# A change to a kernel

A Trainium2 kernel in Tile. Each change is traced through the code before it is run; then its result is given, and at the end why.

## The inputs

From the reference program:

~~~python
D_MODEL = 2048
BATCH = 1
SEQ = 256
DEPTH = 1
HEAD_DIM = 128
MOBA_HEADS = 8
MOBA_BLOCK = 256
MOBA_TOPK = 3
MOBA_Q_CHUNK = 32
SB_HEADS = 8
SB_Q_BLOCK = 128
POOL_WINDOWS = (2, 4, 8, 16)
POOL_GROUPS = len(POOL_WINDOWS)
POOL_GROUP = 256
POOL_WIDTH = POOL_GROUP * POOL_GROUPS
MOBA_WIDTH = MOBA_HEADS * HEAD_DIM
SB_WIDTH = SB_HEADS * HEAD_DIM
N_BRANCH = 3
IN_WIDTH = 3 * MOBA_WIDTH + POOL_WIDTH + 3 * SB_WIDTH + N_BRANCH * D_MODEL
D_FF = -(-8 * D_MODEL // (3 * 256)) * 256
REL_BUCKETS = 32
REL_MAX_EXACT = 16
REL_MAX_DIST = 2048
EPS = 1e-6
NEG = -1e30
kernel_name = "hybrid_moba_pool_stickbreak_block"
_drawn_inputs = setup_inputs
def setup_inputs(seed: int = 0) -> dict:
    key = jax.random.key(seed)
    ks = jax.random.split(key, 16)
    nrm = lambda k, shape, fan: jax.random.normal(k, shape, jnp.float32) * (fan ** -0.5)
    return {
        "x": jax.random.normal(ks[0], (BATCH, SEQ, D_MODEL), jnp.float32),
        "norm_mix": 1.0 + 0.02 * jax.random.normal(ks[1], (DEPTH, D_MODEL), jnp.float32),
        "norm_ffn": 1.0 + 0.02 * jax.random.normal(ks[2], (DEPTH, D_MODEL), jnp.float32),
        "w_in": nrm(ks[3], (DEPTH, D_MODEL, IN_WIDTH), D_MODEL),
        "w_pool": nrm(ks[4], (DEPTH, POOL_GROUPS, POOL_GROUP, POOL_GROUP), POOL_GROUP),
        "pool_scale": 1.0 + 0.02 * jax.random.normal(ks[5], (DEPTH, POOL_WIDTH), jnp.float32),
        "w_br_a": nrm(ks[6], (DEPTH, MOBA_WIDTH, D_MODEL), MOBA_WIDTH),
        "w_br_b": nrm(ks[7], (DEPTH, POOL_WIDTH, D_MODEL), POOL_WIDTH),
        "w_br_c": nrm(ks[8], (DEPTH, SB_WIDTH, D_MODEL), SB_WIDTH),
        "w_out": nrm(ks[9], (DEPTH, D_MODEL, D_MODEL), D_MODEL),
        "w_gate": nrm(ks[10], (DEPTH, D_MODEL, D_FF), D_MODEL),
        "w_up": nrm(ks[11], (DEPTH, D_MODEL, D_FF), D_MODEL),
        "w_down": nrm(ks[12], (DEPTH, D_FF, D_MODEL), D_FF),
        "rel_bias": 0.5 * jax.random.normal(ks[13], (MOBA_HEADS, REL_BUCKETS), jnp.float32),
        "norm_final": 1.0 + 0.02 * jax.random.normal(ks[14], (D_MODEL,), jnp.float32),
    }
def setup_inputs(seed=0):
    import zlib
    import numpy as np
    out = dict(_drawn_inputs(seed))
    spreads = {}
    factors = {'norm_mix': 4.138, 'norm_ffn': 12.543, 'pool_scale': 6.064, 'norm_final': 7.749}
    for name, (base, spread) in spreads.items():
        noise = np.random.default_rng([zlib.crc32(name.encode()), seed]).standard_normal(out[name].shape)
        drawn = base * np.exp(spread * noise) if base else spread * noise
        out[name] = __import__('jax').numpy.asarray(drawn.astype(out[name].dtype))
    for name, factor in factors.items():
        out[name] = (out[name] * factor).astype(out[name].dtype)
    return out
~~~

## The kernel

This version passes the check below. Lines that stand in the diff are not repeated here, as marked.

~~~python
from contextlib import ExitStack
import numpy as np
import concourse.bass as bass
import concourse.tile as tile
from concourse import mybir
from concourse._compat import with_exitstack
from concourse.masks import make_identity
F32 = mybir.dt.float32
F32R = mybir.dt.float32r
AF = mybir.ActivationFunctionType
OP = mybir.AluOpType
AX = mybir.AxisListType
P = 128
D_MODEL = 2048
SEQ = 256
HEAD_DIM = 128
HEADS = 8
WIDTH = HEADS * HEAD_DIM
POOL_WINDOWS = (2, 4, 8, 16)
POOL_GROUP = 256
D_FF = 5632
REL_BUCKETS = 32
REL_MAX_EXACT = 16
REL_MAX_DIST = 2048
EPS = 1e-6
NEG = -1e30
NT = SEQ // P
KT = D_MODEL // P
CH = 512
PARTS = ((0, 6), (6, 11))
def bucket_spans():
    n = np.arange(SEQ)
    nf = np.maximum(n, 1).astype(np.float32)
    large = REL_MAX_EXACT + (
        np.log(nf / REL_MAX_EXACT) / np.float32(np.log(REL_MAX_DIST / REL_MAX_EXACT))
        * (REL_BUCKETS - REL_MAX_EXACT)
    ).astype(np.int32)
    b = np.where(n < REL_MAX_EXACT, n, np.minimum(large, REL_BUCKETS - 1))
    return [(int(v), int(n[b == v].min()), int(n[b == v].max())) for v in np.unique(b)]
@with_exitstack
def trunk(ctx: ExitStack, tc: tile.TileContext, x, norm_mix, norm_ffn, w_in, w_pool, pool_scale,
          w_br_a, w_br_b, w_br_c, w_out, w_gate, w_up, w_down, rel_bias, norm_final, out):
    nc = tc.nc
    x, out = x[0], out[0]
    w_in, w_pool, w_out = w_in[0], w_pool[0], w_out[0]
    w_br = (w_br_a[0], w_br_b[0], w_br_c[0])
# ... lines 47 to 56 stand in the diff
        return f"{s}_{uid[0]}"
# ... lines 58 to 68 stand in the diff
            nc.vector.tensor_tensor(lo, src, f32(hi), OP.subtract)
# ... lines 70 to 79 stand in the diff
    nc.scalar.dma_start(nrows[32:40], pool_scale[0].rearrange("(k p) -> k p", p=P))
    rel = const.tile([HEADS, REL_BUCKETS], F32, name="rel")
    nc.scalar.dma_start(rel, rel_bias)
# ... lines 83 to 187 stand in the diff
            nc.gpsimd.tensor_copy(ext[:, SEQ - 1 - hi:SEQ - lo],
                                  rel[:, b:b + 1].to_broadcast([HEADS, hi - lo + 1]))
        ext_d = dram.tile([HEADS, 384], F32, name="ext_d")
        nc.gpsimd.dma_start(ext_d, ext)
        flipped = slot([HEADS, SEQ])
        nc.gpsimd.dma_start(flipped, bass.AP(tensor=ext_d.tensor, offset=ext_d.offset,
                                             ap=[[1, P], [384, HEADS], [1, SEQ]]))
        swap = const.tile([P, P], F32, name="swap")
# ... lines 196 to 292 stand in the diff
            for many, n in ((first, P + 16), (then, P)):
                b = bands[:, at:at + n]
                at += n
                nc.gpsimd.memset(b, 1.0 / w)
                if many is first:
                    for s in range(w - 1):
                        nc.gpsimd.memset(b[:, s:s + 1], 1.0 / (s + 1))
                nc.gpsimd.affine_select(out=b, in_=b, pattern=[[1, n]], base=0, channel_multiplier=-1,
                                        compare_op=OP.is_ge, fill=0.0)
                nc.gpsimd.affine_select(out=b, in_=b, pattern=[[-1, n]], base=w - 1, channel_multiplier=1,
# ... lines 303 to 318 stand in the diff
                nc.tensor.matmul(ps[:, i, :P + 16], u[:, 0, s], first[c2], start=True, stop=False,
                                 skip_group_check=True)
# ... lines 321 to 330 stand in the diff
                                     start=k == 0, stop=k == 1)
# ... lines 332 to 420 stand in the diff
def kernel(**inputs):
    import concourse.bacc as bacc
    from concourse.bass_utils import run_bass_kernel_spmd
    nc = bacc.Bacc("TRN2", target_bir_lowering=False, num_devices=1)
    arrays, args = {}, []
    for n in _INS:
        a = np.ascontiguousarray(inputs[n])
        arrays[f"in_{n}_dram"] = a
        args.append(nc.dram_tensor(f"in_{n}_dram", a.shape, mybir.dt.from_np(a.dtype), kind="ExternalInput").ap())
    for i, (shape, dtype) in enumerate(_OUTS):
        dt = mybir.dt.from_np(np.dtype(dtype))
        args.append(nc.dram_tensor(f"out_{i}_dram", shape, dt, kind="ExternalOutput").ap())
    with tile.TileContext(nc) as tc:
        trunk(tc, *args)
    r = run_bass_kernel_spmd(nc, [arrays], core_ids=[0])
    return r.results[0]["out_0_dram"]
~~~

## The check

Each version is built for the chip and then run in the instruction-level simulator with its race detector on. The run must end, and the outputs must be finite and agree with the reference within bounds. A version can fail by a data race, a semaphore race, a deadlock, NaN or inf, wrong values, a read of memory that it has not written, or a refusal by the build. The simulator fills memory that was never written with NaN and refuses most reads of bytes that still belong to an earlier tile. Tile gives a tile its slot at its first write; tiles of one tag take their slots in the order in which the code first writes them, while other ready work may be reordered; a deadlock over slots is found when the kernel is built.

## Change 1, to the kernel above

~~~diff
--- before.py
+++ after.py
@@ -47,10 +47,11 @@
     w_gate, w_up, w_down = w_gate[0], w_up[0], w_down[0]
     const = ctx.enter_context(tc.tile_pool(name="const", bufs=1))
     slots = ctx.enter_context(tc.tile_pool(name="slots", bufs=14))
-    wpool = ctx.enter_context(tc.tile_pool(name="wpool", bufs=3))
+    wpool = ctx.enter_context(tc.tile_pool(name="wpool", bufs=4))
     work = ctx.enter_context(tc.tile_pool(name="work", bufs=2))
     psum = ctx.enter_context(tc.tile_pool(name="psum", bufs=4, space=bass.MemoryType.PSUM))
     dram = ctx.enter_context(tc.tile_pool(name="dram", bufs=1, space=bass.MemoryType.DRAM))
+    ctx.enter_context(tc.manual_schedule())
     uid = [0]
     def name(s):
         uid[0] += 1
@@ -58,11 +59,19 @@
     def slot(shape, dt=F32):
         return slots.tile([P] + shape, dt, tag="slot", name=name("slot"))
     def wk():
-        return work.tile([P, CH], F32, tag="wk", name=name("wk"), bufs=5)
+        return work.tile([P, CH], F32, tag="wk", name=name("wk"), bufs=7)
+    def t3():
+        return work.tile([P, 768], F32, tag="t3", name=name("t3"), bufs=4)
     def bank(tag, bufs):
         return psum.tile([P, CH], F32, tag=tag, name=name(tag), bufs=bufs)
+    def tp():
+        return bank("tp", 2)
     def f32(ap):
         return ap.bitcast(F32)
+    def cols(n):
+        return slice(n * CH, (n + 1) * CH)
+    def toks(t):
+        return slice(t * P, (t + 1) * P)
     def split(hi, lo, src, scale=None):
         if scale is None:
             nc.scalar.activation(hi, src, AF.Copy)
@@ -70,10 +79,19 @@
         else:
             nc.scalar.activation(hi, src, AF.Copy, scale=scale)
             nc.vector.scalar_tensor_tensor(lo, src, scale, f32(hi), OP.mult, OP.subtract)
+    def branch():
+        return slot([HEADS, SEQ], F32R), slot([HEADS, SEQ], F32R)
+    class Halves:
+        def __init__(self, n=KT):
+            self.hi = [slot([8, SEQ], F32R) for _ in range(n // 8)]
+            self.lo = [slot([8, SEQ], F32R) for _ in range(n // 8)]
+        def __call__(self, kt):
+            return self.hi[kt // 8][:, kt % 8, :], self.lo[kt // 8][:, kt % 8, :]
     xt = [slot([D_MODEL]) for _ in range(NT)]
-    for c in range(4):
+    def load_x(c):
         for t in range(NT):
-            nc.sync.dma_start(xt[t][:, c * CH:(c + 1) * CH], x[t * P:(t + 1) * P, c * CH:(c + 1) * CH])
+            nc.sync.dma_start(xt[t][:, cols(c)], x[toks(t), cols(c)])
+    load_x(0)
     nrows = const.tile([40, P], F32, name="nrows")
     nc.scalar.dma_start(nrows[0:16], norm_mix[0].rearrange("(k p) -> k p", p=P))
     nc.scalar.dma_start(nrows[16:32], norm_ffn[0].rearrange("(k p) -> k p", p=P))
@@ -83,105 +101,173 @@
     ident = const.tile([P, P], F32, name="ident")
     make_identity(nc, ident)
     ncols = const.tile([P, 40], F32, name="ncols")
-    pt = bank("tp", 2)
+    pt = tp()
     nc.tensor.transpose(pt[:, :40], nrows, ident[:40, :40])
     nc.vector.tensor_copy(ncols, pt[:, :40])
-    eps_t = const.tile([P, 1], F32, name="eps_t")
-    nc.vector.memset(eps_t, EPS)
-    def rstd_of(ss, n, tag):
-        a = const.tile([P, 6], F32, name=name(tag))
-        if n > 1:
-            nc.vector.tensor_reduce(a[:, 0:1], ss, AX.X, OP.add)
-            ss = a[:, 0:1]
-        nc.vector.tensor_scalar(a[:, 1:2], ss, 1.0 / D_MODEL, EPS, OP.mult, OP.add)
-        nc.scalar.activation(a[:, 2:3], a[:, 1:2], AF.Sqrt)
-        nc.vector.reciprocal(a[:, 3:4], a[:, 2:3])
-        r = a[:, 3:4]
-        nc.vector.scalar_tensor_tensor(a[:, 4:5], r, r, a[:, 1:2], OP.mult, OP.mult)
-        nc.vector.tensor_scalar(a[:, 4:5], a[:, 4:5], -0.5, 1.5, OP.mult, OP.add)
-        nc.vector.tensor_mul(a[:, 5:6], r, a[:, 4:5])
-        return a[:, 5:6]
-    def transposed(dst_hi, dst_lo, srcs, scale=None):
-        pt = bank("tp", 2)
+    def rstd_of(a):
+        nc.vector.tensor_reduce(a[:, 4:5], a[:, 0:4], AX.X, OP.add)
+        nc.vector.tensor_scalar(a[:, 5:6], a[:, 4:5], 1.0 / D_MODEL, EPS, OP.mult, OP.add)
+        nc.scalar.activation(a[:, 6:7], a[:, 5:6], AF.Sqrt)
+        r = a[:, 7:8]
+        nc.vector.reciprocal(r, a[:, 6:7])
+        nc.vector.scalar_tensor_tensor(a[:, 8:9], r, r, a[:, 5:6], OP.mult, OP.mult)
+        nc.vector.tensor_scalar(a[:, 8:9], a[:, 8:9], -0.5, 1.5, OP.mult, OP.add)
+        nc.vector.tensor_mul(a[:, 9:10], r, a[:, 8:9])
+    def stat(tag):
+        return [const.tile([P, 10], F32, name=name(tag)) for _ in range(NT)]
+    def square_sum(dst, src):
+        nc.scalar.activation(wk(), src, AF.Square, accum_out=dst)
+    def transposed(dst, srcs, scale=None):
+        pt = tp()
         for t in range(NT):
-            nc.tensor.transpose(pt[:, t * P:(t + 1) * P], srcs[t], ident)
-        split(dst_hi, dst_lo, pt[:, :SEQ], scale)
-    class Halves:
-        def __init__(self, n=KT):
-            self.hi = [slot([8, SEQ], F32R) for _ in range(n // 8)]
-            self.lo = [slot([8, SEQ], F32R) for _ in range(n // 8)]
-        def at(self, kt):
-            return self.hi[kt // 8][:, kt % 8, :], self.lo[kt // 8][:, kt % 8, :]
+            nc.tensor.transpose(pt[:, toks(t)], srcs[t], ident)
+        split(*dst, pt[:, :SEQ], scale)
+    st1, st2, st3 = stat("st1"), stat("st2"), stat("st3")
+    rstd1 = [st1[t][:, 9:10] for t in range(NT)]
+    rstd2 = [st2[t][:, 9:10] for t in range(NT)]
+    rstd3 = [st3[t][:, 9:10] for t in range(NT)]
+    qscale = [const.tile([P, 1], F32, name=name("qs")) for _ in range(NT)]
     xT = Halves()
-    for kt in range(KT):
-        hi, lo = xT.at(kt)
-        transposed(hi, lo, [xt[t][:, kt * P:(kt + 1) * P] for t in range(NT)], ncols[:, kt:kt + 1])
-    rstd1, qscale = [], []
-    for t in range(NT):
-        ss = const.tile([P, 1], F32, name=name("ss"))
-        junk = slot([D_MODEL])
-        nc.scalar.activation(junk, xt[t], AF.Square, accum_out=ss)
-        rstd1.append(rstd_of(ss, 1, "rstd1"))
-        qs = const.tile([P, 1], F32, name=name("qs"))
-        nc.vector.tensor_scalar(qs, rstd1[t], HEAD_DIM ** -0.5, None, OP.mult)
-        qscale.append(qs)
-    def project(lhs, kts, w, row0, col0):
-        acc = [bank("acc", 4) for _ in range(NT)]
-        n = len(kts)
-        quads = [(i, min(4, n - i)) for i in range(0, n, 4)]
-        for i, m in quads:
-            raw = wpool.tile([P, 4, CH], F32, tag="raw", name=name("raw"), bufs=3)
-            src = w[row0 + i * P:row0 + (i + m) * P, col0:col0 + CH]
-            nc.sync.dma_start(raw[:, :m, :], src.rearrange("(j p) c -> p j c", p=P))
-            for h in range(0, m, 2):
-                k = min(2, m - h)
-                whi = wpool.tile([P, 2, CH], F32R, tag="whi", name=name("whi"), bufs=4)
-                wlo = wpool.tile([P, 2, CH], F32R, tag="wlo", name=name("wlo"), bufs=4)
-                split(whi[:, :k, :], wlo[:, :k, :], raw[:, h:h + k, :])
-                for j in range(k):
-                    hi, lo = lhs(kts[i + h + j])
-                    for t in range(NT):
-                        s = slice(t * P, (t + 1) * P)
-                        nc.tensor.matmul(acc[t], hi[:, s], whi[:, j, :], start=i + h + j == 0, stop=False)
-                        nc.tensor.matmul(acc[t], lo[:, s], whi[:, j, :], start=False, stop=False)
-                for j in range(k):
-                    hi, lo = lhs(kts[i + h + j])
-                    for t in range(NT):
-                        s = slice(t * P, (t + 1) * P)
-                        nc.tensor.matmul(acc[t], hi[:, s], wlo[:, j, :], start=False,
-                                         stop=i + h + j == n - 1)
-        return acc
-    def proj_in(col):
-        return project(xT.at, range(KT), w_in, 0, col)
-    def tokens_to_T(dst, acc, scales, c):
-        for t in range(NT):
-            y = wk()
-            nc.scalar.activation(y, acc[t], AF.Copy, scale=scales[t])
-            pt = bank("tp", 2)
-            for j in range(4):
-                nc.tensor.transpose(pt[:, j * P:(j + 1) * P], y[:, j * P:(j + 1) * P], ident)
-            nc.vector.tensor_copy(dst[:, 4 * c:4 * c + 4, t * P:(t + 1) * P],
-                                  pt.rearrange("p (h s) -> p h s", h=4))
-    def qkv(base):
-        qT, kT, v = slot([HEADS, SEQ]), slot([HEADS, SEQ]), slot([NT, WIDTH])
-        for c in range(2):
-            tokens_to_T(qT, proj_in(base + c * CH), qscale, c)
-        for c in range(2):
-            tokens_to_T(kT, proj_in(base + WIDTH + c * CH), rstd1, c)
-        for c in range(2):
-            acc = proj_in(base + 2 * WIDTH + c * CH)
-            for t in range(NT):
-                nc.scalar.activation(v[:, t, c * CH:(c + 1) * CH], acc[t], AF.Copy, scale=rstd1[t])
-        return qT, kT, v
+    def prepare_x(kt):
+        transposed(xT(kt), [xt[t][:, kt * P:(kt + 1) * P] for t in range(NT)], ncols[:, kt:kt + 1])
+    side = []
+    clock = [0]
+    def beside(gen, after=1, lag=2):
+        side.append([clock[0] + after, lag, gen])
+    def step_side():
+        for e in side:
+            if e[0] <= clock[0]:
+                side.remove(e)
+                try:
+                    next(e[2])
+                    e[0] = clock[0] + e[1]
+                    side.append(e)
+                except StopIteration:
+                    pass
+                return True
+        return False
+    def finish_side():
+        while side:
+            clock[0] += 1
+            step_side()
+    class Group:
+        def __init__(self, lhs, kts, w, row0, col0, after, before=None, whole=None, staggered=False):
+            self.lhs, self.kts, self.w, self.row0, self.col0 = lhs, list(kts), w, row0, col0
+            self.after, self.before, self.staggered = after, before, staggered
+            self.raw, self.cut = {}, {}
+    def fetch(g, i, parts=1):
+        if i % 4:
+            return
+        m = 4
+        raw = wpool.tile([P, m, CH], F32, tag="raw", name=name("raw"), bufs=3)
+        r = g.row0 + i * P
+        for p in range(parts):
+            k = m // parts
+            src = g.w[r + p * k * P:r + (p + 1) * k * P, g.col0:g.col0 + CH]
+            nc.sync.dma_start(raw[:, p * k:(p + 1) * k, :], src.rearrange("(j p) c -> p j c", p=P))
+        g.raw[i], g.raw[i + 2] = raw[:, 0:2, :], raw[:, 2:4, :]
+    def cut(g, i):
+        whi = wpool.tile([P, 2, CH], F32R, tag="whi", name=name("whi"))
+        wlo = wpool.tile([P, 2, CH], F32R, tag="wlo", name=name("wlo"))
+        split(whi, wlo, g.raw.pop(i))
+        g.cut[i] = whi, wlo
+    def multiply(g, i, ts=range(NT)):
+        whi, wlo = g.cut[i]
+        n = len(g.kts)
+        if i == 0 and 0 in ts:
+            g.acc = [bank("acc", 4) for _ in range(NT)]
+        lhs = g.lhs()
+        for j in range(2):
+            hi, lo = lhs(g.kts[i + j])
+            for t in ts:
+                nc.tensor.matmul(g.acc[t], hi[:, toks(t)], whi[:, j, :], start=i + j == 0, stop=False)
+                nc.tensor.matmul(g.acc[t], lo[:, toks(t)], whi[:, j, :], start=False, stop=False)
+        for j in range(2):
+            hi, lo = lhs(g.kts[i + j])
+            for t in ts:
+                nc.tensor.matmul(g.acc[t], hi[:, toks(t)], wlo[:, j, :], start=False, stop=i + j == n - 1)
+    def run(groups, startup):
+        units = [(g, i) for g in groups for i in range(0, len(g.kts), 2)]
+        done = {"fetch": 0, "cut": 0}
+        def advance(what, upto):
+            while done[what] < min(upto, len(units)):
+                u = done[what]
+                if what == "fetch":
+                    if u in (2, 4, 6):
+                        load_x(u // 2)
+                    fetch(*units[u], parts=2 if u < 2 else 1)
+                else:
+                    if u < KT // 2:
+                        prepare_x(2 * u)
+                        prepare_x(2 * u + 1)
+                    cut(*units[u])
+                done[what] += 1
+        j = 0
+        while j < len(units):
+            lead = 2 if j < KT // 2 - 2 else 4
+            advance("fetch", j + lead + (4 if j else 2))
+            advance("cut", j + lead)
+            g, i = units[j]
+            if i == 0 and g.before:
+                g.before()
+            if g.staggered and len(g.kts) - i == 8:
+                for t in range(NT):
+                    for k in range(4):
+                        multiply(g, i + 2 * k, [t])
+                    g.after(g.acc, t)
+                return
+            multiply(g, i)
+            if j in startup:
+                startup[j]()
+            if i + 2 == len(g.kts):
+                g.after(g.acc)
+            clock[0] += 1
+            step_side()
+            j += 1
+    def proj_in(col, after, before=None):
+        return Group(lambda: xT, range(KT), w_in, 0, col, after, before)
+    live = {}
+    def heads_T(key, base, c, scales):
+        def before():
+            if c == 0:
+                live[key] = slot([HEADS, SEQ])
+        def turn(ys):
+            for t in range(NT):
+                pt = tp()
+                for j in range(4):
+                    nc.tensor.transpose(pt[:, j * P:(j + 1) * P], ys[t][:, j * P:(j + 1) * P], ident)
+                nc.vector.tensor_copy(live[key][:, 4 * c:4 * c + 4, toks(t)], pt.rearrange("p (h s) -> p h s", h=4))
+                if t == 0:
+                    yield
+        def after(acc):
+            ys = [wk() for _ in range(NT)]
+            for t in range(NT):
+                nc.scalar.activation(ys[t], acc[t], AF.Copy, scale=scales[t])
+            beside(turn(ys), lag=1)
+        return proj_in(base + c * CH, after, before)
+    def tokens(key, base, c, then=None):
+        def before():
+            if c == 0:
+                live[key] = slot([NT, WIDTH])
+        def after(acc):
+            for t in range(NT):
+                nc.scalar.activation(live[key][:, t, cols(c)], acc[t], AF.Copy, scale=rstd1[t])
+            if then:
+                then()
+        return proj_in(base + c * CH, after, before)
+    def qkv(s, base, then):
+        return ([heads_T("q" + s, base, c, qscale) for c in range(2)]
+                + [heads_T("k" + s, base + WIDTH, c, rstd1) for c in range(2)]
+                + [tokens("v" + s, base + 2 * WIDTH, c, then if c else None) for c in range(2)])
     def weighted_values(y, hp, v, pA, pB):
-        py = bank("tp", 2).rearrange("p (h s) -> p h s", h=2)
+        py = tp().rearrange("p (h s) -> p h s", h=2)
         for i in range(2):
             h = 2 * hp + i
             s = slice(h * HEAD_DIM, (h + 1) * HEAD_DIM)
             nc.tensor.matmul(py[:, i, :], v[:, 0, s], pA[i], start=True, stop=False)
             nc.tensor.matmul(py[:, i, P:], v[:, 1, s], pB[i], start=False, stop=True)
         split(y[0][:, 2 * hp:2 * hp + 2, :], y[1][:, 2 * hp:2 * hp + 2, :], py)
-    def make_bias():
+    def bias_rows():
         ext = const.tile([HEADS, 384], F32, name="ext")
         nc.gpsimd.memset(ext, NEG)
         for b, lo, hi in bucket_spans():
@@ -196,97 +282,95 @@
         nc.gpsimd.memset(swap, 0.0)
         nc.gpsimd.affine_select(out=swap, in_=swap, pattern=[[1, P]], base=-(P - 1), channel_multiplier=1,
                                 compare_op=OP.not_equal, fill=1.0)
-        bias = slot([HEADS, SEQ])
+        return flipped, swap
+    def make_bias(flipped, swap):
+        live["bias"] = bias = slot([HEADS, SEQ])
         for hp in range(HEADS // 2):
-            pt = bank("tp", 2)
+            pt = tp()
             nc.tensor.matmul(pt, swap, flipped[:, 2 * hp:2 * hp + 2, :].rearrange("p h c -> p (h c)"),
                              start=True, stop=True)
             nc.vector.tensor_copy(bias[:, 2 * hp:2 * hp + 2, :], pt.rearrange("p (h c) -> p h c", h=2))
-        return bias
-    def block_attention(qT, kT, v, bias, y):
-        for hp in range(HEADS // 2):
-            s1 = bank("s", 2).rearrange("p (h c) -> p h c", h=2)
-            s0 = bank("s", 2)[:, :SEQ].rearrange("p (h c) -> p h c", h=2)
-            for i in range(2):
-                h = 2 * hp + i
-                nc.tensor.matmul(s1[:, i, :], qT[:, h, P:], kT[:, h, :], start=True, stop=True)
-                nc.tensor.matmul(s0[:, i, :], qT[:, h, :P], kT[:, h, :P], start=True, stop=True)
-            hs = slice(2 * hp, 2 * hp + 2)
-            lg = work.tile([P, 2, 384], F32, tag="t3", name=name("lg"), bufs=4)
-            nc.vector.tensor_tensor(lg[:, :, :SEQ], s1, bias[:, hs, :], OP.add)
-            nc.vector.tensor_tensor(lg[:, :, SEQ:], s0, bias[:, hs, P:], OP.add)
-            st = work.tile([P, 3, 4], F32, tag="st", name=name("st"))
-            nc.vector.tensor_reduce(st[:, 0, 0:2], lg[:, :, :SEQ], AX.X, OP.max, negate=True)
-            nc.vector.tensor_reduce(st[:, 0, 2:4], lg[:, :, SEQ:], AX.X, OP.max, negate=True)
-            pr = work.tile([P, 2, 384], F32, tag="t3", name=name("pr"), bufs=4)
-            for j, sl in ((0, slice(0, SEQ)), (2, slice(SEQ, 384))):
-                for i in range(2):
-                    nc.scalar.activation(pr[:, i, sl], lg[:, i, sl], AF.Exp, bias=st[:, 0, j + i:j + i + 1],
-                                         accum_out=st[:, 1, j + i:j + i + 1])
-            nc.vector.reciprocal(st[:, 2, :], st[:, 1, :])
-            for j, sl in ((0, slice(0, SEQ)), (2, slice(SEQ, 384))):
-                for i in range(2):
-                    nc.vector.tensor_scalar(pr[:, i, sl], pr[:, i, sl], st[:, 2, j + i:j + i + 1], None, OP.mult)
-            pA, pB = [], []
-            for i in range(2):
-                pt = bank("s", 2)
-                nc.tensor.transpose(pt[:, 0:P], pr[:, i, SEQ:384], ident)
-                nc.tensor.transpose(pt[:, P:2 * P], pr[:, i, 0:P], ident)
-                nc.tensor.transpose(pt[:, 2 * P:384], pr[:, i, P:2 * P], ident)
-                prT = work.tile([P, 384], F32, tag="prT", name=name("prT"), bufs=2)
-                nc.vector.tensor_copy(prT, pt[:, :384])
-                pA.append(prT[:, :SEQ])
-                pB.append(prT[:, SEQ:])
-            weighted_values(y, hp, v, pA, pB)
+            yield
+    def block_attention(hp):
+        qT, kT, v, bias, y = (live[k] for k in ("qa", "ka", "va", "bias", "ya"))
+        s1 = bank("s", 2).rearrange("p (h c) -> p h c", h=2)
+        s0 = bank("s", 2)[:, :SEQ].rearrange("p (h c) -> p h c", h=2)
+        for i in range(2):
+            h = 2 * hp + i
+            nc.tensor.matmul(s1[:, i, :], qT[:, h, P:], kT[:, h, :], start=True, stop=True)
+            nc.tensor.matmul(s0[:, i, :], qT[:, h, :P], kT[:, h, :P], start=True, stop=True)
+        hs = slice(2 * hp, 2 * hp + 2)
+        pr = t3().rearrange("p (h c) -> p h c", h=2)
+        nc.vector.tensor_tensor(pr[:, :, :SEQ], s1, bias[:, hs, :], OP.add)
+        nc.vector.tensor_tensor(pr[:, :, SEQ:], s0, bias[:, hs, P:], OP.add)
+        st = work.tile([P, 3, 4], F32, tag="st", name=name("st"), bufs=4)
+        nc.vector.tensor_reduce(st[:, 0, 0:2], pr[:, :, :SEQ], AX.X, OP.max, negate=True)
+        nc.vector.tensor_reduce(st[:, 0, 2:4], pr[:, :, SEQ:], AX.X, OP.max, negate=True)
+        parts = [(j + i, pr[:, i, sl]) for j, sl in ((0, slice(0, SEQ)), (2, slice(SEQ, 384))) for i in range(2)]
+        for j, p in parts:
+            nc.scalar.activation(p, p, AF.Exp, bias=st[:, 0, j:j + 1], accum_out=st[:, 1, j:j + 1])
+        yield
+        nc.vector.reciprocal(st[:, 2, :], st[:, 1, :])
+        for j, p in parts:
+            nc.vector.tensor_scalar(p, p, st[:, 2, j:j + 1], None, OP.mult)
+        yield
+        pA, pB = [], []
+        for i in range(2):
+            pt = bank("s", 2)
+            nc.tensor.transpose(pt[:, 0:P], pr[:, i, SEQ:384], ident)
+            nc.tensor.transpose(pt[:, P:2 * P], pr[:, i, 0:P], ident)
+            nc.tensor.transpose(pt[:, 2 * P:384], pr[:, i, P:2 * P], ident)
+            prT = work.tile([P, 384], F32, tag="prT", name=name("prT"), bufs=2)
+            nc.vector.tensor_copy(prT, pt[:, :384])
+            pA.append(prT[:, :SEQ])
+            pB.append(prT[:, SEQ:])
+        yield
+        weighted_values(y, hp, v, pA, pB)
+    tri = const.tile([P, P], F32, name="tri")
+    full = const.tile([P, P], F32, name="full")
     def stick_constants():
-        tri = const.tile([P, P], F32, name="tri")
         nc.gpsimd.memset(tri, -1.0)
         nc.gpsimd.affine_select(out=tri, in_=tri, pattern=[[-1, P]], base=0, channel_multiplier=1,
                                 compare_op=OP.is_ge, fill=0.0)
-        full = const.tile([P, P], F32, name="full")
         nc.gpsimd.memset(full, -1.0)
-        return tri, full
     def strictly_before(ap):
         nc.gpsimd.affine_select(out=ap, in_=ap, pattern=[[0, 2], [1, P]], base=0, channel_multiplier=-1,
                                 compare_op=OP.is_gt, fill=0.0)
-    def stick_attention(qT, kT, v, tri, full, y):
-        for hp in range(HEADS // 2):
-            zA = bank("s", 2)
-            zB = bank("s", 2)[:, :SEQ]
-            zAh = zA.rearrange("p (h t) -> p h t", h=2)
-            zBh = zB.rearrange("p (h t) -> p h t", h=2)
-            for i in range(2):
-                h = 2 * hp + i
-                nc.tensor.matmul(zAh[:, i, :], kT[:, h, :P], qT[:, h, :], start=i == 0, stop=False,
-                                 skip_group_check=True)
-                nc.tensor.matmul(zBh[:, i, :], kT[:, h, P:], qT[:, h, P:], start=i == 0, stop=False,
-                                 skip_group_check=True)
-            e = work.tile([P, 768], F32, tag="t3", name=name("sb_e"), bufs=4)
-            sp = work.tile([P, 768], F32, tag="t3", name=name("sb_sp"), bufs=4)
-            nc.scalar.activation(e[:, :CH], zA, AF.Abs)
-            nc.scalar.activation(e[:, CH:], zB, AF.Abs)
-            nc.scalar.activation(e, e, AF.Exp, scale=-1.0)
-            nc.scalar.activation(e, e, AF.Ln, bias=1.0)
-            nc.vector.scalar_tensor_tensor(sp[:, :CH], zA, 0.0, e[:, :CH], OP.max, OP.add)
-            nc.vector.scalar_tensor_tensor(sp[:, CH:], zB, 0.0, e[:, CH:], OP.max, OP.add)
-            spA = sp[:, :CH].rearrange("p (h t) -> p h t", h=2)
-            spB = sp[:, CH:].rearrange("p (h t) -> p h t", h=2)
-            strictly_before(spA[:, :, :P])
-            strictly_before(spB)
-            for i in range(2):
-                nc.tensor.matmul(zAh[:, i, :], tri, spA[:, i, :], start=False, stop=False, skip_group_check=True)
-                nc.tensor.matmul(zAh[:, i, P:], full, spB[:, i, :], start=False, stop=i == 1,
-                                 skip_group_check=True)
-                nc.tensor.matmul(zBh[:, i, :], tri, spB[:, i, :], start=False, stop=i == 1,
-                                 skip_group_check=True)
-            a = work.tile([P, 768], F32, tag="t3", name=name("sb_a"), bufs=4)
-            nc.scalar.activation(a[:, :CH], zA, AF.Exp)
-            nc.scalar.activation(a[:, CH:], zB, AF.Exp)
-            aA = a[:, :CH].rearrange("p (h t) -> p h t", h=2)
-            aB = a[:, CH:].rearrange("p (h t) -> p h t", h=2)
-            strictly_before(aA[:, :, :P])
-            strictly_before(aB)
-            weighted_values(y, hp, v, [aA[:, i, :] for i in range(2)], [aB[:, i, :] for i in range(2)])
+    def stick_attention(hp):
+        qT, kT, v, y = (live[k] for k in ("qc", "kc", "vc", "yc"))
+        zA = bank("s", 2)
+        zB = bank("s", 2)[:, :SEQ]
+        zAh = zA.rearrange("p (h t) -> p h t", h=2)
+        zBh = zB.rearrange("p (h t) -> p h t", h=2)
+        for i in range(2):
+            h = 2 * hp + i
+            nc.tensor.matmul(zAh[:, i, :], kT[:, h, :P], qT[:, h, :], start=i == 0, stop=False,
+                             skip_group_check=True)
+            nc.tensor.matmul(zBh[:, i, :], kT[:, h, P:], qT[:, h, P:], start=i == 0, stop=False,
+                             skip_group_check=True)
+        e = t3()
+        eA = e[:, :CH].rearrange("p (h t) -> p h t", h=2)
+        eB = e[:, CH:].rearrange("p (h t) -> p h t", h=2)
+        nc.scalar.activation(e[:, :CH], zA, AF.Abs)
+        nc.scalar.activation(e[:, CH:], zB, AF.Abs)
+        nc.scalar.activation(e, e, AF.Exp, scale=-1.0)
+        nc.scalar.activation(e, e, AF.Ln, bias=1.0)
+        yield
+        nc.vector.scalar_tensor_tensor(e[:, :CH], zA, 0.0, e[:, :CH], OP.max, OP.add)
+        nc.vector.scalar_tensor_tensor(e[:, CH:], zB, 0.0, e[:, CH:], OP.max, OP.add)
+        strictly_before(eA[:, :, :P])
+        strictly_before(eB)
+        yield
+        for i in range(2):
+            nc.tensor.matmul(zAh[:, i, :], tri, eA[:, i, :], start=False, stop=False, skip_group_check=True)
+            nc.tensor.matmul(zAh[:, i, P:], full, eB[:, i, :], start=False, stop=i == 1, skip_group_check=True)
+            nc.tensor.matmul(zBh[:, i, :], tri, eB[:, i, :], start=False, stop=i == 1, skip_group_check=True)
+        nc.scalar.activation(e[:, :CH], zA, AF.Exp)
+        nc.scalar.activation(e[:, CH:], zB, AF.Exp)
+        strictly_before(eA[:, :, :P])
+        strictly_before(eB)
+        yield
+        weighted_values(y, hp, v, [eA[:, i, :] for i in range(2)], [eB[:, i, :] for i in range(2)])
     def window_matrices():
         first, then, bands, at = [], [], slot([D_MODEL]), 0
         for w in POOL_WINDOWS:
@@ -303,16 +387,15 @@
                                         compare_op=OP.is_ge, fill=0.0)
                 nc.gpsimd.tensor_tensor(b[:, :P], b[:, :P], ident, OP.subtract)
                 many.append(b)
-        return first, then
-    def pooling(base, y):
-        u = slot([NT, WIDTH])
-        for c in range(2):
-            acc = proj_in(base + c * CH)
-            for t in range(NT):
-                nc.scalar.activation(u[:, t, c * CH:(c + 1) * CH], acc[t], AF.Copy, scale=rstd1[t])
+        live["first"], live["then"] = first, then
+    def pooling():
+        live["yb"] = y = branch()
+        u, first, then = live["u"], live["first"], live["then"]
         pT = slot([HEADS, SEQ])
+        wp = slot([8, POOL_GROUP])
+        nc.sync.dma_start(wp, w_pool.rearrange("g (k p) d -> p (g k) d", p=P))
         for c2 in range(4):
-            ps = bank("tp", 2).rearrange("p (h s) -> p h s", h=2)
+            ps = tp().rearrange("p (h s) -> p h s", h=2)
             for i in range(2):
                 c = 2 * c2 + i
                 s = slice(c * P, (c + 1) * P)
@@ -321,10 +404,9 @@
                 nc.tensor.matmul(ps[:, i, P:], u[:, 1, s], then[c2], start=False, stop=True,
                                  skip_group_check=True)
             nc.vector.tensor_copy(pT[:, 2 * c2:2 * c2 + 2, :], ps)
-        wp = slot([8, POOL_GROUP])
-        nc.sync.dma_start(wp, w_pool.rearrange("g (k p) d -> p (g k) d", p=P))
+            yield
         for g in range(4):
-            ps = bank("tp", 2).rearrange("p (h s) -> p h s", h=2)
+            ps = tp().rearrange("p (h s) -> p h s", h=2)
             for i in range(2):
                 for k in range(2):
                     nc.tensor.matmul(ps[:, i, :], wp[:, 2 * g + k, i * P:(i + 1) * P], pT[:, 2 * g + k, :],
@@ -332,89 +414,156 @@
             for i in range(2):
                 c = 2 * g + i
                 split(y[0][:, c, :], y[1][:, c, :], ps[:, i, :], ncols[:, 32 + c:33 + c])
-    def branch():
-        return slot([HEADS, SEQ], F32R), slot([HEADS, SEQ], F32R)
-    first, then = window_matrices()
-    tri, full = stick_constants()
-    a_qkv = qkv(0)
-    bias = make_bias()
-    ya = branch()
-    block_attention(*a_qkv, bias, ya)
-    yb = branch()
-    pooling(3 * WIDTH, yb)
-    c_qkv = qkv(4 * WIDTH)
-    yc = branch()
-    stick_attention(*c_qkv, tri, full, yc)
-    mT = Halves()
+            yield
+    def start_block():
+        live["ya"] = branch()
+        for hp in range(HEADS // 2):
+            beside(block_attention(hp), after=1 + hp, lag=3)
+    def start_pooling():
+        beside(pooling(), lag=1)
+    def start_stick():
+        live["yc"] = branch()
+        for hp in range(HEADS // 2):
+            beside(stick_attention(hp), after=1 + 4 * hp, lag=2)
+    mT, h, hT = [], [], []
+    gates, m = {}, {}
+    def gate(n, b):
+        def after(acc):
+            gates[b] = g = [wk() for _ in range(NT)]
+            for t in range(NT):
+                nc.scalar.activation(g[t], acc[t], AF.Sigmoid, scale=rstd1[t])
+        return proj_in(7 * WIDTH + b * D_MODEL + n * CH, after)
+    def br(n, b):
+        key = ("ya", "yb", "yc")[b]
+        def lhs():
+            y = live[key]
+            return lambda kt: (y[0][:, kt, :], y[1][:, kt, :])
+        def before():
+            if n == 0:
+                finish_side()
+                if b == 0:
+                    mT.append(Halves())
+        def turn(m):
+            for j in range(4):
+                transposed(mT[0](4 * n + j), [m[t][:, j * P:(j + 1) * P] for t in range(NT)])
+                if j % 2:
+                    yield
+        def after(acc):
+            for t in range(NT):
+                g = gates[b][t]
+                if b == 0:
+                    m[t] = work.tile([P, CH], F32, tag="m", name=name("m"), bufs=2)
+                    nc.vector.tensor_mul(m[t], acc[t], g)
+                else:
+                    nc.vector.tensor_mul(g, acc[t], g)
+                    nc.vector.tensor_add(m[t], m[t], g)
+            if b == 2:
+                beside(turn(dict(m)), lag=1)
+        return Group(lhs, range(HEADS), w_br[b], 0, n * CH, after, before)
+    def output(n):
+        xr = []
+        def before():
+            if n == 0:
+                h.extend(slot([D_MODEL]) for _ in range(NT))
+                hT.append(Halves())
+            for t in range(NT):
+                xr.append(wk())
+                nc.sync.dma_start(xr[t], x[toks(t), cols(n)])
+        def turn():
+            for j in range(4):
+                kt = 4 * n + j
+                transposed(hT[0](kt), [h[t][:, kt * P:(kt + 1) * P] for t in range(NT)], ncols[:, 16 + kt:17 + kt])
+                if j % 2:
+                    yield
+        def after(acc):
+            for t in range(NT):
+                nc.vector.tensor_add(h[t][:, cols(n)], acc[t], xr[t])
+                square_sum(st2[t][:, n:n + 1], h[t][:, cols(n)])
+            beside(turn(), lag=1)
+            if n == 3:
+                for t in range(NT):
+                    rstd_of(st2[t])
+        return Group(lambda: mT[0], range(KT), w_out, 0, n * CH, after, before)
+    act, sg = {}, {}
+    gf = []
+    def load_gf():
+        gf.append(slot([D_MODEL]))
+        nc.sync.dma_start(gf[0], bass.AP(tensor=norm_final.tensor, offset=norm_final.offset,
+                                         ap=[[0, P], [1, D_MODEL]]))
+    def ff_gate(f):
+        def after(acc):
+            for t in range(NT):
+                sg[t] = wk()
+                nc.scalar.activation(sg[t], acc[t], AF.Silu, scale=rstd2[t])
+        return Group(lambda: hT[0], range(KT), w_gate, 0, f * CH, after)
+    def ff_up(f):
+        def turn(a):
+            for j in range(4):
+                transposed((act[f][:, j, :], act[f][:, 4 + j, :]), [a[t][:, j * P:(j + 1) * P] for t in range(NT)])
+                if j % 2:
+                    yield
+        def after(acc):
+            act[f] = slot([8, SEQ], F32R)
+            for t in range(NT):
+                nc.vector.scalar_tensor_tensor(sg[t], acc[t], rstd2[t], sg[t], OP.mult, OP.mult)
+            beside(turn(dict(sg)), lag=1)
+        return Group(lambda: hT[0], range(KT), w_up, 0, f * CH, after)
+    def down(part, n):
+        f0, f1 = PARTS[part]
+        last = part == len(PARTS) - 1
+        cs = cols(n)
+        def lhs():
+            return lambda kt: (act[kt // 4][:, kt % 4, :], act[kt // 4][:, 4 + kt % 4, :])
+        def before():
+            if part == 0 and n == 0:
+                load_gf()
+        def after(acc, *t):
+            for t in t or range(NT):
+                nc.vector.tensor_add(h[t][:, cs], acc[t], h[t][:, cs])
+                if last:
+                    square_sum(st3[t][:, n:n + 1], h[t][:, cs])
+                    if n < 3:
+                        nc.vector.tensor_mul(h[t][:, cs], h[t][:, cs], gf[0][:, cs])
+                    else:
+                        final_norm(t)
+        return Group(lhs, range(4 * f0, 4 * f1), w_down, f0 * CH, n * CH, after, before, staggered=last and n == 3)
+    def final_norm(t):
+        rstd_of(st3[t])
+        r = rstd3[t]
+        for n in (3, 1, 2, 0):
+            hn = h[t][:, cols(n)]
+            if n == 3:
+                nc.vector.scalar_tensor_tensor(hn, hn, r, gf[0][:, cols(n)], OP.mult, OP.mult)
+            elif n == 0:
+                nc.vector.tensor_scalar(hn, hn, r, None, OP.mult)
+            else:
+                nc.scalar.activation(hn, hn, AF.Copy, scale=r)
+            nc.sync.dma_start(out[toks(t), cols(n)], hn)
+    groups = qkv("a", 0, start_block)
+    groups += [tokens("u", 3 * WIDTH, c, start_pooling if c else None) for c in range(2)]
+    groups += qkv("c", 4 * WIDTH, start_stick)
     for n in range(D_MODEL // CH):
-        m = [work.tile([P, CH], F32, tag="m", name=name("m"), bufs=3) for _ in range(NT)]
-        for b, y in enumerate((ya, yb, yc)):
-            acc = proj_in(7 * WIDTH + b * D_MODEL + n * CH)
-            g = [wk() for _ in range(NT)]
-            for t in range(NT):
-                nc.scalar.activation(g[t], acc[t], AF.Sigmoid, scale=rstd1[t])
-            acc = project(lambda kt: (y[0][:, kt, :], y[1][:, kt, :]), range(HEADS), w_br[b], 0, n * CH)
-            for t in range(NT):
-                if b == 0:
-                    nc.vector.tensor_mul(m[t], acc[t], g[t])
-                else:
-                    nc.vector.tensor_mul(g[t], acc[t], g[t])
-                    nc.vector.tensor_add(m[t], m[t], g[t])
-        for j in range(4):
-            hi, lo = mT.at(4 * n + j)
-            transposed(hi, lo, [m[t][:, j * P:(j + 1) * P] for t in range(NT)])
-    h = [slot([D_MODEL]) for _ in range(NT)]
-    ss2 = [const.tile([P, 4], F32, name=name("ss2")) for _ in range(NT)]
-    hT = Halves()
-    for n in range(D_MODEL // CH):
-        cs = slice(n * CH, (n + 1) * CH)
-        acc = project(mT.at, range(KT), w_out, 0, n * CH)
+        groups += [gate(n, b) for b in range(3)] + [br(n, b) for b in range(3)]
+    groups += [output(n) for n in range(D_MODEL // CH)]
+    for part, (f0, f1) in enumerate(PARTS):
+        for f in range(f0, f1):
+            groups += [ff_gate(f), ff_up(f)]
+        groups += [down(part, n) for n in range(D_MODEL // CH)]
+    def first_norm():
         for t in range(NT):
-            xr = wk()
-            nc.sync.dma_start(xr, x[t * P:(t + 1) * P, cs])
-            nc.vector.tensor_add(h[t][:, cs], acc[t], xr)
-            junk = wk()
-            nc.scalar.activation(junk, h[t][:, cs], AF.Square, accum_out=ss2[t][:, n:n + 1])
-        for j in range(4):
-            kt = 4 * n + j
-            hi, lo = hT.at(kt)
-            transposed(hi, lo, [h[t][:, kt * P:(kt + 1) * P] for t in range(NT)], ncols[:, 16 + kt:17 + kt])
-    rstd2 = [rstd_of(ss2[t], 4, "rstd2") for t in range(NT)]
-    gf = slot([D_MODEL])
-    nc.sync.dma_start(gf, bass.AP(tensor=norm_final.tensor, offset=norm_final.offset, ap=[[0, P], [1, D_MODEL]]))
-    ss3 = [const.tile([P, 4], F32, name=name("ss3")) for _ in range(NT)]
-    for part, (f0, f1) in enumerate(PARTS):
-        act = {}
-        for f in range(f0, f1):
-            acc = project(hT.at, range(KT), w_gate, 0, f * CH)
-            sg = [wk() for _ in range(NT)]
-            for t in range(NT):
-                nc.scalar.activation(sg[t], acc[t], AF.Silu, scale=rstd2[t])
-            acc = project(hT.at, range(KT), w_up, 0, f * CH)
-            act[f] = slot([8, SEQ], F32R)
-            for t in range(NT):
-                nc.vector.scalar_tensor_tensor(sg[t], acc[t], rstd2[t], sg[t], OP.mult, OP.mult)
-            for j in range(4):
-                transposed(act[f][:, j, :], act[f][:, 4 + j, :], [sg[t][:, j * P:(j + 1) * P] for t in range(NT)])
-        for n in range(D_MODEL // CH):
-            cs = slice(n * CH, (n + 1) * CH)
-            acc = project(lambda kt: (act[kt // 4][:, kt % 4, :], act[kt // 4][:, 4 + kt % 4, :]),
-                          range(4 * f0, 4 * f1), w_down, f0 * CH, n * CH)
-            for t in range(NT):
-                nc.vector.tensor_add(h[t][:, cs], acc[t], h[t][:, cs])
-                if part == len(PARTS) - 1:
-                    junk = wk()
-                    nc.scalar.activation(junk, h[t][:, cs], AF.Square, accum_out=ss3[t][:, n:n + 1])
-                    nc.vector.tensor_mul(h[t][:, cs], h[t][:, cs], gf[:, cs])
-    for t in range(NT):
-        r = rstd_of(ss3[t], 4, "rstd3")
-        for n in range(D_MODEL // CH):
-            cs = slice(n * CH, (n + 1) * CH)
-            if n % 2:
-                nc.scalar.activation(h[t][:, cs], h[t][:, cs], AF.Copy, scale=r)
-            else:
-                nc.vector.tensor_scalar(h[t][:, cs], h[t][:, cs], r, None, OP.mult)
-            (nc.sync if n % 2 else nc.scalar).dma_start(out[t * P:(t + 1) * P, cs], h[t][:, cs])
+            rstd_of(st1[t])
+            nc.vector.tensor_scalar(qscale[t], rstd1[t], HEAD_DIM ** -0.5, None, OP.mult)
+    def squares(c):
+        for t in range(NT):
+            square_sum(st1[t][:, c:c + 1], xt[t][:, cols(c)])
+        if c == 3:
+            first_norm()
+    startup = {c + 3: (lambda c=c: squares(c)) for c in range(4)}
+    flipped, swap = bias_rows()
+    stick_constants()
+    beside(make_bias(flipped, swap), after=10, lag=2)
+    beside((window_matrices() for _ in range(1)), after=14)
+    run(groups, startup)
 _INS = ["x", "norm_mix", "norm_ffn", "w_in", "w_pool", "pool_scale", "w_br_a", "w_br_b", "w_br_c",
         "w_out", "w_gate", "w_up", "w_down", "rel_bias", "norm_final"]
 _OUTS = [((1, SEQ, D_MODEL), "float32")]
~~~

### Trace

1. Hunks, in order.
 - Pools: `wpool` default 3→4, and `tc.manual_schedule()` is entered.
 - Helpers: `wk` 5→7 slots, new `t3()` (4 slots of 768 fp32), `tp()`, `cols`, `toks`, `branch`, `Halves.__call__`. `load_x` loads x by column chunk.
 - Norms: `rstd_of` works in a [P, 10] tile; `square_sum` writes its unused output to a `wk`.
 - Projection: `project` becomes `Group`/`fetch`/`cut`/`multiply`/`run`. Tags are `raw` (3), `whi` and `wlo` (now 4 by pool default), `acc` (4).
 - Side work: `beside`/`step_side`/`finish_side` interleave generators between matmul units.
 - Attention: both loops become one generator per head pair, on tags `s` (2), `t3` (4), `st` (4), `prT` (2) and `tp` (2). The stick path keeps one `e` tile in place of `e`, `sp`, `a`.
 - Pooling becomes one more generator; gates, branches, output and feed-forward become groups, and the last group's `after` calls the final norm; tag `m` 3→2.

2. SBUF space. Slots: 14 × 8192 = 114688. `wpool`: 3 × 8192 + 8 × 4096 = 57344. `work`: 7 × 2048 + 4 × 3072 + 4 × 48 + 2 × 1536 + 2 × 2048 = 33984. `const`: nrows 512, rel 128, ident 512, ncols 160, stats 240, qs 8, ext 1536, swap, tri and full 1536, giving 4632. The sum is 210648 against about 208 KiB (about 212,800). Padding small tiles to 32 bytes adds 264. It fits. PSUM is tp 2 + acc 4 + s 2 = 8 banks, exactly full.

3. Does x arrive before it is read? At j=0 `lead` is 2, so fetch goes to 4. Unit 2 calls `load_x(1)`, which covers kt 4–7, first used by `prepare_x(4)` in cut unit 2, at j=1. `load_x(3)` runs at fetch unit 6, at j=1, before `squares(3)` at j=6. `first_norm` at j=6 precedes the first `qscale` read, after j=7. These close.

4. Weight tiles. In the steady state at unit j, cuts j..j+3 are live: 4 `whi` and 4 `wlo`, equal to the slots. The staggered tail starts with 4 units left, all cut, so it also fits. For `raw`, the lead changes at j=6: fetch goes from 11 to 14, while cuts have reached only unit 6. Raw 6/7 still has unit 7 uncut, 8/9 and 10/11 are uncut, and unit 12 needs a fourth tile on 3 slots. Is this a cycle? The new write is a DMA on `nc.sync`, and the release comes from `cut` of unit 7 on ScalarE and VectorE. That cut needs only raw 6/7 and x data whose loads were issued earlier, so with engines running separately the sync queue merely waits. A scheduler walking a single total order would stall here; the printed lines do not settle which applies.

5. Large slots. Around unit 14: xT 4, flipped, bias, bands, qa. During block attention: xT 4, bias, bands, q, k, v, ya 2, u = 12. During pooling: xT 4, ya 2, bands, u, yb 2, pT, wp = 12. At the branches: xT 4, six y tiles, mT 4 = 14. Feed-forward: h 2, hT 4, gf 1, act 6 = 13. All fit.

6. Block attention order. Clock equals j before the increment. `start_block` runs at j=47, so `after=1 + hp` gives due times 48, 49, 50, 51. `step_side` advances one generator per unit and re-appends it with due +3. By hand: 48 hp0, 49 hp1, 50 hp2, 51 hp3 (ahead of hp0 in the list), 52–55 second steps, 56–59 third steps, 60–63 fourth steps. `pr` is live in steps 1–3, four tiles on four `t3` slots; `st` also fits.

7. What about `prT`? Step 3 writes two tiles per head pair: `prT = work.tile([P, 384], F32, tag="prT", name=name("prT"), bufs=2)`. They are read in step 4 by `weighted_values(y, hp, v, pA, pB)`. At 56 hp0 fills both slots. At 57 hp1 writes its `prT` by `nc.vector.tensor_copy(prT, pt[:, :384])`, needing hp0's slot, whose last reader is a matmul traced at 60.

8. Could TensorE reach that matmul while VectorE waits? At 57 hp1's transposes fill both `s` banks. At 58 hp2's first transpose needs an `s` bank, freed only by hp1's blocked VectorE copy. hp0's step 4 lies behind it in TensorE's order. VectorE is blocked too, so the later `wlo` halves of `split` do not appear either. The Trainium skill's PSUM page says matmuls start and complete in program order. If the traced order is kept, as `manual_schedule` names, this is a closed cycle: hp1 copy → hp0 matmul → hp2 transpose → hp1 copy.

9. Stick attention. `start_stick` at j=111 gives due times 112, 116, 120, 124. hp0 takes step 1 at 112 and step 2 at 114, due again at 116. The list is then [hp1, hp2, hp3, hp0], so at 116 the loop picks hp1 first. hp1 step 1 takes `zA = bank("s", 2)` and writes it by matmul. hp0 still holds both banks, needed by its `start=False` matmuls in step 3, traced at 117. TensorE would wait for a release that needs its own later instructions: a second, more direct cycle.

10. Remaining places. In-place `e`: the Ln result is read and overwritten at the same elements by `scalar_tensor_tensor`, then masked, multiplied and overwritten by Exp, all visible tile dependencies. The formula is unchanged. Shared-bank accumulation keeps `start=i == 0` on the bank's first matmul only. Gates hold 6 of 7 `wk`. `m` tiles: the n=0 pair is read by `turn` during the next gates, before the next `br` writes. Final norm multiplies n=3 by both r and gf, the other columns by r after gf. Values hold.

11. Weighing. Space, operands and arithmetic close. The fault met first for certain in traced order is `prT` with four head pairs in round-robin on two slots; the `s` banks in stick attention repeat it at unit 116. Only free reordering of hp0's later matmuls ahead of the blocked work would escape, and the change enters `tc.manual_schedule()`, whose body is not printed but whose name points to the written order. The forecast is a slot deadlock, found at the build.

Verdict before the run: it deadlocks (chance of passing: 14 in 100).

### Result

The version deadlocked.

~~~text
DeadlockException: Deadlock detected!
Tile prT_258_1518 (needed by I-1519, InstTensorCopy from kernel.py::324) is waiting for a slot of tag 'prT' of pool 'work' (bufs=2); all of that tag's slots are held by prT_250_1488, prT_252_1494.
Tile s_264_1544 (needed by I-1545, InstMatmult from kernel.py::320) is waiting for a slot of tag 's' of pool 'psum' (bufs=2); all of that tag's slots are held by s_257_1514, s_259_1520.
Tile whi_275_1586 (needed by I-1588, InstActivation from kernel.py::77) is waiting for a slot of tag 'whi' of pool 'wpool' (bufs=4); all of that tag's slots are held by whi_247_1466, whi_253_1496, whi_262_1528, whi_268_1556.
Tile raw_274_1584 (needed by I-1585, InstDMACopy from kernel.py::167) is waiting for a slot of tag 'raw' of pool 'wpool' (bufs=3); all of that tag's slots are held by raw_241_1420, raw_246_1464, raw_261_1526.
If the tiles on a line above must be live at the same time, raise bufs= for their tag or give some of them another tag.
  line 582, in kernel: with tile.TileContext(nc) as tc:
~~~

## Trying a fix

Steps 6 to 8 found it: prT_258_1518 is hp1's first, prT_250_1488 and prT_252_1494 are hp0's pair, and s_264_1544 is hp2's transpose bank. A repair must keep head pairs from overlapping; step 9's stick collision on `s` needs the same, while eight `prT` buffers exceed SBUF.

~~~diff
--- before.py
+++ after.py
@@ -419,5 +419,5 @@
         live["ya"] = branch()
         for hp in range(HEADS // 2):
-            beside(block_attention(hp), after=1 + hp, lag=3)
+            beside(block_attention(hp), after=1 + 4 * hp, lag=1)
     def start_pooling():
         beside(pooling(), lag=1)
@@ -425,5 +425,5 @@
         live["yc"] = branch()
         for hp in range(HEADS // 2):
-            beside(stick_attention(hp), after=1 + 4 * hp, lag=2)
+            beside(stick_attention(hp), after=1 + 4 * hp, lag=1)
     mT, h, hT = [], [], []
     gates, m = {}, {}
~~~

Four steps at lag 1 fill each spacing of four. Block pairs run at clocks 48-51 through 60-63, so pooling's first step at 64 finds q, k, v and bias released. Stick pairs run from 112 to 127, before the branches at unit 136. Every `prT` and `s` slot is released by earlier traced work. Space is unchanged. The remaining risk is a later fault that the deadlock hid, since units past 57 were not shown to finish; the recounted tags all close. Chance of passing: 86 in 100.

The patched version passed the check.

The run confirms that the patched version builds and passes in the simulator; it was not run on a chip. The patch cures the slot cycle but adds more order than needed. "A repair must keep head pairs from overlapping" is too strong: among the block pairs only the third and fourth steps needed it, and deleting the `yield` between them would by the trace remove the `prT` cycle, though that was not run. The stick pairs need only their first three steps kept apart, because `zA` and `zB` hold both `s` banks until the third. All interleaving between head pairs is given up. The stick line was not tested alone.

## Why change 1 failed

Tiles that are live together need as many slots in their tag, and here eight `prT` tiles would be written before the first reader on `bufs=2`. The message's closing advice gives the rule. In the earlier kernel two slots sufficed because each head pair ran `weighted_values` before the next pair wrote its own `prT`. The `whi` and `raw` lines are likely followers of the blocked VectorE copy.

On a chip. The build stops while the instructions are being ordered, so no program exists and nothing reaches a chip.

The trace in hindsight. The forecast was right, and steps 6 to 8 decided it. Step 11 leaned on the name of `tc.manual_schedule()`, whose body is not printed; the result bears that reading out. It also settles step 4's doubt, since ordering got well past the fourth `raw` tile at unit 6. Step 9's second cycle was not run here. The patched version lacks it: at `lag=1` hp0's four stick steps end at clock 115, before hp1's first at 116.

To carry over. When a loop body becomes several generators interleaved in a fixed order, run the queue by hand and, for each tag written before a `yield` and read after it, count the tiles live across all generators against `bufs`.
